# A change to a kernel

A Trainium2 kernel in raw Bass. Each change is traced through the code before it is run; then its result is given, and at the end why.

## The inputs

From the reference program:

~~~python
D_MODEL = 1024
BATCH = 1
SEQ = 512
DEPTH = 2
DEC_BATCH = 8
DEC_SEQ = 1
PAST_LEN = 1024
PAGE_SIZE = 128
N_HEADS = 16
HEAD_DIM = 64
KV_HEADS_A = 4
KV_HEADS_B = 2
G_A = N_HEADS // KV_HEADS_A
G_B = N_HEADS // KV_HEADS_B
IDX_HEADS = 8
IDX_DIM = 64
TOPK_MAX = 256
WINDOW = 128
Q_BLOCK = 128
N_BUCKETS = 32
MAX_DISTANCE = 128
D_FF = 4 * D_MODEL
ALPHA = (2 * DEPTH) ** 0.25
BETA = (8 * DEPTH) ** -0.25
N_A_LAYERS = (DEPTH + 1) // 2
N_B_LAYERS = DEPTH // 2
LN_EPS = 1e-5
NEG = -1e30
ATTN_SCALE = HEAD_DIM ** -0.5
IDX_SCALE = IDX_HEADS ** -0.5 * IDX_DIM ** -0.5
A_SIZES = [N_HEADS * HEAD_DIM, KV_HEADS_A * HEAD_DIM, KV_HEADS_A * HEAD_DIM, IDX_HEADS * IDX_DIM, IDX_DIM, IDX_HEADS]
A_IN = sum(A_SIZES)
A_SPLIT_POINTS = [int(c) for c in np.cumsum(A_SIZES)[:-1]]
B_SIZES = [N_HEADS * HEAD_DIM, KV_HEADS_B * HEAD_DIM, KV_HEADS_B * HEAD_DIM]
B_IN = sum(B_SIZES)
B_SPLIT_POINTS = [int(c) for c in np.cumsum(B_SIZES)[:-1]]
~~~

The reference program's inputs, by name, type and shape:

~~~text
x_prompt: float32 [1, 512, 1024]
x_sample: float32 [8, 1, 1024]
cache_k: float32 [1, 80, 128, 4, 64]
cache_v: float32 [1, 80, 128, 4, 64]
cache_idx_k: float32 [1, 80, 128, 64]
state_win_k: float32 [1, 8, 128, 2, 64]
state_win_v: float32 [1, 8, 128, 2, 64]
page_table: int32 [8, 8]
rel_bias_table: float32 [32, 16]
a_w_in: float32 [1, 1024, 2120]
a_w_out: float32 [1, 1024, 1024]
a_idx_ln_g: float32 [1, 64]
a_idx_ln_b: float32 [1, 64]
b_w_in: float32 [1, 1024, 1280]
b_w_out: float32 [1, 1024, 1024]
b_sink: float32 [1, 16]
ln1_g: float32 [2, 1024]
ln1_b: float32 [2, 1024]
ln2_g: float32 [2, 1024]
ln2_b: float32 [2, 1024]
mlp_w1: float32 [2, 1024, 4096]
mlp_w2: float32 [2, 4096, 1024]
~~~

## The kernel

This version passes the check below. Parts that the changes do not touch are left out, as marked.

~~~python
from contextlib import ExitStack
import math
import numpy as np
import concourse.bass as bass
from concourse import mybir
F32 = mybir.dt.float32
F32R = mybir.dt.float32r
I32 = mybir.dt.int32
ALU = mybir.AluOpType
ACT = mybir.ActivationFunctionType
AXX = mybir.AxisListType.X
P = 128
D = 1024
KT = D // P
SEQ, DB = 512, 8
TOK = SEQ + DB
TG = TOK // 2
NH, HD = 16, 64
# ... lines 19 to 24 left out
ALPHA = (2 * 2) ** 0.25
NEG = -1e30
TAKEN = -3.0e38
EPS = 1e-5
QSCALE = HD ** -0.5
ISCALE = IDXH ** -0.5 * HD ** -0.5
QT = SEQ // P
NATW = HD + IDXH + 256
PAIRS = NH // 2
A_IN, A_OUT, MLP0, B_IN, B_OUT, MLP1, U_END = 0, 14, 22, 86, 96, 104, 168
CHUNKS = 4
# ... lines 36 to 43 left out
V_HALF, V_LATE = (8, 10), (9, 11, 13, 14, 15)
# ... lines 45 to 51 left out
SEVEN = CHUNKS - 1
A11, A12, S4, A22, S3, S1, S2 = range(7)
BANK = {A12: 0, S4: 1, A22: 2, S3: 3, S1: 4, S2: 5, A11: 6}
HOME = (4, 0, 5, 1, 6, 2, 7, 3)
class Sevens:
    def __init__(self, base, layer, c):
        self.c, self.layer = c, layer
# ... lines 59 to 67 left out
    def unit(self, p, block):
        return self.first + 2 * p + (block == A22)
    def slot(self, p, block):
# ... lines 71 to 85 left out
class Turns:
    def __init__(self, blocks, n0, pb, ptb, out_hi, out_lo, by_pair=False):
# ... lines 88 to 90 left out
        else:
            for t in range(QT):
                lo, hi = blocks(t)
# ... lines 94 to 101 left out
    def heads_at(self, i):
        t, p, pairs, lo, hi = self.steps[i]
# ... lines 104 to 142 left out
def program(nc, io):
    with ExitStack() as ctx:
        words = [0]
        base = nc.sbuf_base
# ... lines 147 to 158 left out
        YA = place("YA", [P, KT, TOK], at=6 * TOK)
        SEQS = place("SEQS", [16, 640], at=12 * TOK)
        X32 = place("X32", [P, KT, TOK])
        KVX = place("KVX", [P, 2, NPG, 256], at=14 * TOK)
        xw = words[0]
        XH = place("XH", [P, KT, TOK], F32R)
        XL = place("XL", [P, KT, TOK], F32R)
# ... lines 166 to 172 left out
        SR = place("SR", [HD, 1025], at=hw + 4104)
# ... lines 174 to 177 left out
        OV = place("OV", [112, 2, 256], at=hw + 4104 + 1032)
# ... lines 179 to 187 left out
        WHI = place("WHI", [P, 2, KT, P], F32R)
        WLO = place("WLO", [P, 2, KT, P], F32R)
# ... lines 190 to 192 left out
        PTD = place("PTD", [P, NPG, P], at=rw)
        WRAW = place("WRAW", [P, 3, KT, P], at=words[0])
# ... lines 195 to 203 left out
        WN = place("WN", [P, KT, NATW])
# ... lines 205 to 208 left out
        VW = place("VW", [P, DB, P], at=ww)
        QBB = place("QBB", [P, DB * 144], at=ww + 1024)
# ... lines 211 to 223 left out
        RNH = place("RNH", [P, 8, 4, P], F32R, at=xw + 16640)
        RNL = place("RNL", [P, 8, 4, P], F32R, at=xw + 16640 + 8 * 512)
# ... lines 226 to 230 left out
        HRAW = place("HRAW", [P, 3, TG], at=kw + 1024 + 2080)
# ... lines 232 to 238 left out
        LNP = place("LNP", [P, 4, 2, KT])
# ... lines 240 to 242 left out
        WB = place("WB", [HD, P])
# ... lines 244 to 271 left out
        PS = ctx.enter_context(nc.psum_tensor("PS", [P, 8, 512], F32))
        PSF = PS[:].rearrange("p a b -> p (a b)")
# ... lines 274 to 278 left out
        raw_in = [sem("raw_in0"), sem("raw_in1")]
# ... lines 280 to 291 left out
        hi_done = sem("hi_done")
        lo_pool, lo_dve = sem("lo_pool"), sem("lo_dve")
# ... lines 294 to 330 left out
        blk_hi, blk_lo, s_sum, prod = sem("blk_hi"), sem("blk_lo"), sem("s_sum"), sem("prod")
        acc, ht_done, tl_done = sem("acc"), sem("ht_done"), sem("tl_done")
        t_one, t_raw = sem("t_one"), sem("t_raw")
        ya_init, comb, bt_back = sem("ya_init"), sem("comb"), sem("bt_back")
        def wait_product(eng, sv, p, block):
            if block in (A12, A22):
                eng.wait_ge(unit_done, sv.unit(p, block) + 1)
# ... lines 338 to 390 left out
        def _(sp):
            def load_unit(u, slot):
                sp.dma_start(WRAW[:, slot, :, :].rearrange("p k m -> p (k m)"),
                             io["wall"][bass.ds(u, 1), :, :].rearrange("o p n -> (o p) n")
                             ).then_inc(raw_in[slot], 16)
            sp.dma_start(PT[:], io["pt"]).then_inc(pt_in, 16)
            for q in range(4):
                k = slice(2 * q, 2 * q + 2)
                sp.dma_start(WN[:, k, :], io["wn"][:, k, :]).then_inc(x_in[q], 16)
                sp.dma_start(X32[:, k, :], io["xT"][:, k, :]).then_inc(x_in[q], 16)
# ... lines 401 to 416 left out
            def early(i, s):
                sp.wait_ge(lo_dve, i * 2 + (s - 1))
# ... lines 419 to 437 left out
            late = (12,) + V_HALF + V_LATE
# ... lines 439 to 453 left out
            sp.dma_start(X32[:], io["xT"]).then_inc(x_back, 16)
# ... lines 455 to 458 left out
            def later_units(i):
                for s in range(2):
                    sp.wait_ge(lo_dve, i * 2 + (s - 1 - LO_SKIP))
# ... lines 462 to 483 left out
            for g in range(2):
                for q in range(4):
# ... lines 486 to 488 left out
                    sp.dma_start(io["yT"][:, k, c], X32[:, k, c]).then_inc(outs, 16)
            sp.wait_ge(outs, 16 * (9 + 8))
        @block.gpsimd
        def _(pool):
# ... lines 493 to 499 left out
            def low_part(u, slot):
                pool.wait_ge(hi_done, u + 1)
                nc.gpsimd.tensor_tensor(WLO[:, slot], WRAW[:, slot], WHI[:, slot].bitcast(F32),
                                        ALU.subtract).then_inc(lo_pool, 1)
# ... lines 504 to 511 left out
            for u in range(POOL_LO[0], A_OUT):
                low_part(u, u % 2)
                if u < POOL_LO[0] + 4:
                    load_page(pool, 3, 4 + u - POOL_LO[0])
            load_first_values(pool, 1, numbers)
            load_values(pool, 1, numbers)
            for u in range(A_OUT, POOL_LO[1]):
                low_part(u, u % 2)
            pool.wait_ge(bt_back, 16)
            for h in range(NH):
                nc.gpsimd.tensor_tensor(BT[:, h, 256:512], BT[:, h, 256:512],
                                        CST[:, C_WIN:C_WIN + 2 * P], ALU.add
# ... lines 524 to 540 stand in the diff
            def wait_kv(n):
                pl = KV_PLACE[n]
                by_sp, by_pool, by_act = kv_wait(n)
                if by_sp:
                    pe.wait_ge(kv_sp[pl], by_sp)
                if by_pool:
                    pe.wait_ge(kv_pool[pl], by_pool)
                if by_act:
                    pe.wait_ge(kv_act[pl], by_act)
            def wait_lo(u):
                if u < POOL_LO[0]:
                    pe.wait_ge(lo_dve, u + 1)
                elif u < POOL_LO[1]:
                    pe.wait_ge(lo_pool, u + 1 - POOL_LO[0])
                else:
                    pe.wait_ge(lo_dve, u + 1 - LO_SKIP)
            def part(bank, slot, k, g, hi, lo, done=None):
                for w, parts in ((slot_hi[slot], (hi, lo)), (slot_lo[slot], (hi,))):
                    for x in parts:
                        mm = pe.matmul(PS[:, bank, 0:TG], w[:, k, :],
                                       x[:, k, TG * g:TG * g + TG],
                                       start=(k == 0 and parts == (hi, lo) and x is hi),
                                       stop=(k == KT - 1 and parts == (hi,)))
                if k == KT - 1 and done is not None:
                    mm.then_inc(done, 1)
            def first_mean(n, ev):
                pe.wait_ge(ev_dve, ev + 1)
                for g in range(2):
                    mm = pe.matmul(PS[:, 4 + g, 0:TG], ones, YA[:, 0, TG * g:TG * g + TG],
                                   start=True, stop=True)
                mm.then_inc(mp_mm, 1)
# ... lines 572 to 584 left out
            def last_units(n, b, hi, lo, ev, waits=None, first=None):
                if first:
                    first()
                for j in range(1 if first else 0, 4):
# ... lines 589 to 591 left out
                    unit(None, j % 2, hi, lo,
                         waits if j == 0 else {2: lambda: first_mean(n, ev)} if j == 1 else None)
                for j in range(4):
                    wait_lo(b + 4 + j)
                    pe.wait_ge(ev_dve, ev + 3 + j // 2)
                    for k in range(KT):
                        part(j, LAST_SLOTS[j], k, 0, hi, lo, half_done)
                for j in range(4):
                    for k in range(KT):
                        if j == 0 and k == 6:
                            stats(n, 0, ev)
                        part(4 + j, LAST_SLOTS[j], k, 1, hi, lo, unit_done)
            def first_quad(n, u, ev):
                def x_there(g, q):
                    pe.wait_ge(x_lo, 8 * n + 4 * g + q + 2)
                for q in range(4):
                    x_there(0, q)
                    for j in range(4):
                        if q == 0:
                            wait_lo(u + j)
                        for k in (2 * q, 2 * q + 1):
                            part(j, FIRST_SLOTS[j], k, 0, XH, XL)
                    if q == 1:
                        stats(n, 1, ev)
                for js, qs in ((range(4), (0, 1)), (range(2), (2, 3)), (range(2, 4), (2, 3))):
                    for q in qs:
                        x_there(1, q)
                        for j in js:
                            for k in (2 * q, 2 * q + 1):
# ... lines 621 to 634 stand in the diff
                    waits[0] = lambda: pe.wait_ge(hl_done, c * 8 + (hbase + 5))
                    return waits
                layer = hbase // 32
                def sevens(c):
                    sv = Sevens(base, layer, c)
                    ev = ev_base + 16 * c
                    lower, upper = slice(0, TG), slice(TG, TOK)
                    operand = {A11: (HH[:, 0:4, lower], HL[:, 0:4, lower]),
                               S1: (HH[:, 0:4, upper], HL[:, 0:4, upper]),
                               A12: (HH[:, 4:8, lower], HL[:, 4:8, lower]),
                               S4: (HH[:, 4:8, upper], HL[:, 4:8, upper]),
                               S3: (HHX[:, 0], HLX[:, 0]), S2: (HHX[:, 1], HLX[:, 1]),
                               A22: (HHX[:, 2], HLX[:, 2])}
                    def weights_there(p, block):
                        if block in (A12, A22):
                            pe.wait_ge(lo_dve, sv.unit(p, A22) + 1 - LO_SKIP)
                        else:
                            pe.wait_ge(blk_lo, sv.splits(p, block))
                    def bank_there(p, block):
                        q = sv.pair(p)
                        if block in (A12, S4):
                            pe.wait_ge(ev_dve, ev + 7 + 2 * p)
                        elif block in (A22, S3):
                            pe.wait_ge(ev_dve, ev + 8 + 2 * p)
                        elif block == A11 and p == 0:
# ... lines 660 to 662 left out
                        elif q:
                            pe.wait_ge(acc, 2 * q - (block == A11))
                    def hidden_block(p, block, k):
                        if p:
                            return
                        if block in (A11, S1):
# ... lines 669 to 673 left out
                    def product(p, block, ks):
                        hi, lo = operand[block]
# ... lines 676 to 679 left out
                        for k in ks:
                            hidden_block(p, block, k)
                            for w, x, first in ((RNH, hi, True), (RNH, lo, False),
                                                (RNL, hi, False)):
                                mm = pe.matmul(PS[:, bank, 0:TG], w[:, at, k, :], x[:, k, :],
                                               start=(first and k == 0), stop=(k == 3 and w is RNL))
                        if ks[-1] == 3:
                            mm.then_inc(unit_done if block in (A12, A22) else prod, 1)
# ... lines 688 to 703 left out
                for s in range(2):
                    wait_lo(base + 4 + s)
# ... lines 706 to 714 left out
            def prompt_attention(tn, ktile, vtile, between=None, masked=False, ahead=None):
                n0 = tn.n0
                def logits(i):
                    t, p, pairs, lo, hi = tn.steps[i]
# ... lines 719 to 736 left out
                    for e, g, at in tn.heads_at(i):
                        r = slice(HD * e, HD * e + HD)
                        at += tn.logits_at(i)
                        mm = pe.matmul(PSF[:, at:at + w],
# ... lines 741 to 743 left out
                    mm.then_inc(qk_mm, 1)
                def turn(i):
                    t, p, pairs, lo, hi = tn.steps[i]
# ... lines 747 to 749 left out
                    for e, g, at in tn.heads_at(i):
                        for o in range(at, at + (hi - lo) * P, P):
                            mm = pe.transpose(PSF[:, 2048 + o:2048 + o + P],
                                              tn.pb[i % 3][:, o:o + P], ident)
                    mm.then_inc(pt_mm, 1)
                def output(i):
                    t, p, pairs, lo, hi = tn.steps[i]
# ... lines 757 to 760 left out
                    for kb in range(hi - lo):
                        for e in range(2):
                            probs = tn.ptb[i % 2][:, 512 * e:512 * e + pairs * w].rearrange(
                                "p (g w) -> p g w", w=w)
                            mm = pe.matmul(PS[HD * e:HD * e + HD, 6 + i % 2, 0:pairs * P],
# ... lines 766 to 768 left out
                    mm.then_inc(o_mm, 1)
# ... lines 770 to 782 left out
            for k in range(KT):
                if k % 2 == 0:
                    pe.wait_ge(x_in[k // 2], 32)
                for t in range(5):
                    m = P if t < QT else DB
                    mm = pe.matmul(PS[0:m, t, 0:NATW], X32[:, k, t * P:t * P + m], WN[:, k, :],
                                   start=(k == 0), stop=(k == KT - 1))
                    if k == KT - 1:
                        mm.then_inc(nat_mm, 1)
# ... lines 792 to 808 left out
            def sample_scores():
# ... lines 810 to 812 left out
                for c0, c1 in spans:
                    for c in range(4):
                        mm = pe.matmul(PSF[0:HD, 2048 + c0:2048 + c1],
                                       QB[:, HD * c:HD * c + HD], IK[:, c, c0:c1],
                                       start=(c == 0), stop=(c == 3))
                    mm.then_inc(ds_mm, 1)
            def sample_sums():
                for n, (c0, c1) in enumerate(spans):
                    pe.wait_ge(ds_relu, n + 1)
                    mm = pe.matmul(PSF[:, 2048 + c0:2048 + c1], WB[:], SR[:, c0:c1],
                                   start=True, stop=True)
                mm.then_inc(ds_sum, 1)
# ... lines 825 to 830 left out
            for u in range(STATIC_UNITS):
# ... lines 832 to 850 left out
                slot = 2 * (u - 6)
# ... lines 852 to 864 left out
            for gp in range(2):
                if gp:
                    pe.wait_ge(qb_ready, 2)
                for quad in (range(0, 4), range(4, 8)):
# ... lines 869 to 871 left out
                    for c0 in (0, 512, 1024):
                        for n in quad:
# ... lines 874 to 876 left out
                            if c0 < 1024:
                                mm = pe.matmul(PSF[r, 2048 + c0:2048 + c0 + 512], q,
# ... lines 879 to 881 left out
                                if gp == 1 and c0 == 512:
                                    mm.then_inc(kv_used, 1)
                            else:
                                mm = pe.matmul(PSF[r, 3072:3073], q,
                                               UQ[:, 4 + gp, SEQ + b:SEQ + b + 1],
                                               start=False, stop=end)
            mm.then_inc(dl_mm, 1)
            def sample_out(b):
                return PS[32 * (b % 4):32 * (b % 4) + NH, 6 + b // 4, 0:256]
            def sample_values():
# ... lines 892 to 903 left out
                for quad in (range(0, 4), range(4, 8)):
                    for b in quad:
                        wait_kv(DB + b)
                    for k in range(NPG):
                        for b in quad:
                            mm = pe.matmul(sample_out(b), PTD[:, k, NH * b:NH * b + NH],
                                           kv_place(DB + b)[:, k, :], start=False,
                                           stop=(k == NPG - 1))
                            if k == NPG - 1:
                                mm.then_inc(kv_used, 1)
            pe.wait_ge(idr_ready, 1)
            def sample_a(i):
                if i == -1:
                    sample_values()
                if i == 0:
                    pe.wait_ge(ov_ev, 2)
                    for q in range(2):
                        for gp in range(2):
                            o = 256 * q + 128 * gp
                            mm = pe.transpose(PS[:, 7, o:o + 112], OV[:, q, gp * P:(gp + 1) * P],
                                              CST[0:112, 0:112])
                    mm.then_inc(do_mm, 1)
# ... lines 926 to 939 left out
            def input_tiles(j):
# ... lines 941 to 950 left out
                for k in range(k0, k0 + 4):
                    for w, parts in ((WHI, (XH, XL)), (WLO, (XH,))):
                        for x in parts:
                            for g in range(2):
                                mm = pe.matmul(PS[:, g, 0:TG], w[:, l % 2, k, :],
# ... lines 956 to 958 left out
                if k0:
                    mm.then_inc(unit_done, 1)
            def sample_b(i):
                if i == 10:
# ... lines 963 to 965 left out
                    for b in range(DB):
                        mm = pe.matmul(PS[:, 1, 0:P], QBB[:, b * P:(b + 1) * P],
                                       KW[:, b, 1:129], start=False, stop=(b == DB - 1))
                    mm.then_inc(dl_mm, 1)
# ... lines 970 to 972 left out
                if i == 13:
                    pe.wait_ge(dt_ev, 3)
                    pe.wait_ge(vwin_in, 16 * DB)
                    for b in range(DB):
                        mm = pe.matmul(PS[:, 1, P + b * NH:P + (b + 1) * NH], VW[:, b, :],
                                       PTDB[:, b * NH:(b + 1) * NH], start=True, stop=True)
                    mm.then_inc(do_mm, 1)
# ... lines 980 to 986 left out
            def first_output():
# ... lines 988 to 991 left out
                for k in range(6, KT):
                    part(0, 0, k, 0, HH, HL)
                for k in range(6, KT):
# ... lines 995 to 1002 left out
        def _(act):
            def high_part(u, slot, static=True):
                if isinstance(u, int):
                    act.wait_ge(raw_in[slot], 16 * (u // 2 + 1))
                    if u >= 2:
                        act.wait_ge(unit_done, u - 1)
                nc.scalar.activation(WHI[:, slot], WRAW[:, slot], ACT.Copy).then_inc(hi_done, 1)
            def banks(slot):
                return PS[:, 2 * slot:2 * slot + 2, 0:TG]
            def mlp(n, base, ev_base, nxt):
                layer = base // MLP1
# ... lines 1014 to 1047 stand in the diff
                def block_high(sv, p, block):
                    q, at = sv.pair(p), sv.slot(p, block)
                    if p and block != A11:
                        wait_product(act, sv, p - 1, {A12: A22, S1: S2}.get(block, block))
                    elif p > 1:
                        wait_product(act, sv, p - 2, A11)
                    if block == A11:
                        raw_there(sv, p, A11)
                        nc.scalar.activation(RNH[:, at], WRAW[:, 0, 0:4], ACT.Copy
                                             ).then_inc(blk_hi, 1)
                    elif block == A12:
                        raw_there(sv, p, A12)
                        raw_there(sv, p, A22)
                        nc.scalar.activation(RNH[:, A12:A22 + 1:A22 - A12], WRAW[:, 0:2, 4:8],
                                             ACT.Copy).then_inc(hi_done, 2)
                    elif block == S1:
                        act.wait_ge(s_sum, 3 * q + 2)
                        nc.scalar.activation(RNH[:, S1:S2 + 1], SRAW[:], ACT.Copy
                                             ).then_inc(blk_hi, 1)
                    else:
                        act.wait_ge(s_sum, 3 * q + (1 if block == S3 else 3))
# ... lines 1069 to 1087 stand in the diff
                    next_unit(base + 16 * c + 16)
                    next_unit(base + 16 * c + 17)
                for m in range(8):
                    hidden(SEVEN, m)
                    if m == 0 and layer == 0:
                        act.dma_start(BT[:, :, 256:512], bskew[:, :, 127 + 256:127 + 512]
                                      ).then_inc(bt_back, 16)
                act.wait_ge(comb, 7 * layer + 7)
                last_units(n + 1, base + 56, ev_base + 56, nxt)
            def last_units(n, b, ev, nxt):
                last = nxt == U_END
                def high(u, slot):
                    act.wait_ge(raw_in[u % 2], 16 * (u // 2 + 1))
                    nc.scalar.activation(slot_hi[slot], WRAW[:, u % 2], ACT.Copy
                                         ).then_inc(hi_done, 1)
                def square(out, src):
                    nc.scalar.activation(out, src, ACT.Square).then_inc(sq_done, 1)
                def square_half(g, j):
# ... lines 1106 to 1113 left out
                    square(SQQ[:, j % 2, :], YA[:, 4 + j, TG * g:TG * g + TG])
                def delta_square(g):
# ... lines 1116 to 1118 left out
                    nc.scalar.activation(SQS[:, TG * g:TG * g + TG], PS[:, 4 * g, 0:TG],
                                         ACT.Copy).then_inc(delta, 1)
# ... lines 1121 to 1125 left out
                def odd(g, q):
# ... lines 1127 to 1129 left out
                    nc.scalar.activation(X32[:, k, c], YA[:, k, c], ACT.Identity,
                                         scale=LNP[:, n, 0, k:k + 1],
                                         bias=LNP[:, n, 1, k:k + 1]).then_inc(x_odd, 1)
                def x_high(g, q):
# ... lines 1134 to 1139 left out
                    nc.scalar.activation(XH[:, 2 * q:2 * q + 2, c], X32[:, 2 * q:2 * q + 2, c],
                                         ACT.Copy).then_inc(x_hi, 1)
# ... lines 1142 to 1144 left out
                nc.scalar.activation(MP[:].rearrange("p (g t) -> p g t", g=2), PS[:, 4:6, 0:TG],
                                     ACT.Copy, scale=float(KT)).then_inc(mp_ev, 1)
# ... lines 1147 to 1203 left out
            def prompt_attention(tn, sink, between=None, evict=None, split=None):
                n0 = tn.n0
                def exps(i):
                    t, p, pairs, lo, hi = tn.steps[i]
# ... lines 1208 to 1216 left out
                def turned(i):
                    t, p, pairs, lo, hi = tn.steps[i]
# ... lines 1219 to 1222 left out
                    nc.scalar.activation(
                        tn.ptb[i % 2].rearrange("p (e w) -> p e w", e=2)[:, :, 0:w],
                        PS[:, 4:6, 0:w], ACT.Copy).then_inc(pt_ev, 1)
                def out_high(i):
                    t, p, pairs, lo, hi = tn.steps[i]
                    act.wait_ge(o_mm, n0 + i + 1)
                    nc.scalar.activation(
                        tn.out_hi[:, p:p + pairs, t * P:(t + 1) * P],
                        PS[:, 6 + i % 2, 0:pairs * P].rearrange("p (g q) -> p g q", q=P),
                        ACT.Copy).then_inc(o_hi, 1)
# ... lines 1233 to 1272 left out
            for u in range(STATIC_UNITS):
# ... lines 1274 to 1281 left out
                if u == 6:
# ... lines 1283 to 1288 left out
                    nc.scalar.activation(DS[:], PSF[:, 2048:2048 + 1025], ACT.Copy,
                                         scale=float(ISCALE)).then_inc(ds_ev, 1)
# ... lines 1291 to 1296 left out
                if u < 6:
                    nc.scalar.activation(UQ[:, u, :].rearrange("p (g t) -> p g t", g=2),
                                         banks(u % 2), ACT.Copy).then_inc(ev_act, 1)
# ... lines 1300 to 1303 left out
                if u == 2:
# ... lines 1305 to 1309 left out
                    nc.scalar.activation(
                        WB[:].rearrange("p (b h) -> p b h", b=DB),
                        PS[0:HD, 6, 0:DB].rearrange("p (b o) -> p b o", o=1).broadcast_to(
                            [HD, DB, NH]), ACT.Copy).then_inc(wb_ev, 1)
# ... lines 1314 to 1333 left out
            nc.scalar.activation(BT[:, :, 384:512], BT0[:], ACT.Copy).then_inc(bt_copy, 1)
# ... lines 1335 to 1338 left out
            nc.scalar.activation(PNEW[:], PS[0:DB, 6, 0:P], ACT.Copy).then_inc(dt_ev, 1)
            nc.scalar.activation(PTD[:].rearrange("p k r -> p (k r)"), PSF[:, 2048:2048 + 1024],
                                 ACT.Copy).then_inc(dt_ev, 1)
# ... lines 1342 to 1370 left out
            for j in range(4):
                act.wait_ge(unit_done, B_IN + j + 1)
                nc.scalar.activation(UQ[:, 4 + j, :].rearrange("p (g t) -> p g t", g=2),
                                     quad_banks(j), ACT.Copy,
                                     scale=QSCALE if j >= 2 else 1.0).then_inc(ev_act, 1)
# ... lines 1376 to 1379 left out
            nc.scalar.activation(NAT[0:DB, 4, 0:P], PS[0:DB, 5, 0:P], ACT.Copy).then_inc(vt_ev, 1)
            def query_evict(j):
                if j % 2 and j < 12:
                    l = 4 + j // 2
                    act.wait_ge(unit_done, B_IN + l + 1)
                    nc.scalar.activation(UQ[:, 4 + l, :].rearrange("p (g t) -> p g t", g=2),
                                         banks(0), ACT.Copy, scale=QSCALE).then_inc(ev_act, 1)
# ... lines 1387 to 1389 left out
            def sample_b(i):
# ... lines 1391 to 1395 left out
                if i == 12:
                    act.wait_ge(dt_mm, 2)
                    nc.scalar.activation(PTDB[:], PS[:, 1, 0:P], ACT.Copy).then_inc(dt_ev, 1)
# ... lines 1399 to 1410 left out
        def _(dve):
# ... lines 1412 to 1417 left out
            def low_part(u, slot):
                if isinstance(u, int):
                    dve.wait_ge(hi_done, u + 1)
                V.tensor_tensor(WLO[:, slot], WRAW[:, slot], WHI[:, slot].bitcast(F32),
                                ALU.subtract).then_inc(lo_dve, 1)
            def banks(slot):
                return PS[:, 2 * slot:2 * slot + 2, 0:TG]
            def mlp(n, base, ev_base, nxt):
                sq0 = 0 if base == MLP0 else 32
                layer = sq0 // 32
                halves = (slice(0, TG), slice(TG, TOK))
                def square(c, m, out):
                    src = quad_banks(m) if c == 0 and m < 4 else banks(m % 2)
                    if sq0 + 8 * c + m:
                        dve.wait_ge(hl_done, sq0 + 8 * c + m)
                    dve.wait_ge(relu_done, sq0 + 8 * c + m + 1)
                    V.tensor_tensor(out, RL[:].rearrange("p (g t) -> p g t", g=2),
                                    src, ALU.mult).then_inc(ev_dve, 1)
                def hidden_low(c, j, src):
                    m = j if c == SEVEN else HOME[j]
                    dve.wait_ge(hh_done, sq0 + 8 * c + j + 1)
                    V.tensor_tensor(HL[:, m, :].rearrange("p (g t) -> p g t", g=2), src,
# ... lines 1440 to 1446 stand in the diff
                    g, m = SEVEN * layer + c, HOME[j]
                    done = ev_base + 16 * c + j + 1
                    if m >= 4:
# ... lines 1450 to 1455 stand in the diff
                    if 4 * g + m:
                        dve.wait_ge(tl_done, 4 * g + m)
                    square(c, j, HRAW[:, 0:3:2, :])
                    dve.wait_ge(ev_dve, done)
                    V.tensor_tensor(HRAW[:, 1, :], HRAW[:, 2, :], HRAW[:, 0, :], ALU.subtract
                                    ).then_inc(t_one, 1)
                    after(V.tensor_tensor(TRAW[:, 0, :], HRAW[:, 2, :], S32[:, halves[1]],
                                          ALU.subtract))
                    after(V.tensor_tensor(TRAW[:, 1, :], HRAW[:, 0, :], TRAW[:, 0, :],
# ... lines 1465 to 1474 stand in the diff
                    q = sv.pair(p)
                    a12, a22 = WRAW[:, 0, 4:8], WRAW[:, 1, 4:8]
                    if block == S3:
                        u = sv.unit(p, A22)
                        dve.wait_ge(raw_in[u % 2], 16 * (u // 2 + 1))
                        dve.wait_ge(raw_in[(u - 1) % 2], 16 * ((u - 1) // 2 + 1))
                        if q:
                            dve.wait_ge(blk_lo, 4 * q)
                        V.tensor_tensor(WRAW[:, 2, 0:4], WRAW[:, 1, 0:4], WRAW[:, 0, 0:4],
                                        ALU.subtract).then_inc(s_sum, 1)
                    elif block == S1:
                        dve.wait_ge(s_sum, 3 * q + 1)
                        V.tensor_tensor(SRAW[:].rearrange("p s k m -> p s (k m)"),
                                        WRAW[:, 1:3, 0:4].rearrange("p s k m -> p s (k m)"),
                                        a22.rearrange("p (o k) m -> p o (k m)", o=1).broadcast_to(
                                            [P, 2, 4 * P]), ALU.add).then_inc(s_sum, 1)
                    else:
                        dve.wait_ge(s_sum, 3 * q + 2)
                        V.tensor_tensor(WRAW[:, 2, 4:8], a12, SRAW[:, 1], ALU.subtract
                                        ).then_inc(s_sum, 1)
                def block_low(sv, p, block):
                    at = sv.slot(p, block)
                    if block == A12:
                        both = slice(A12, A22 + 1, A22 - A12)
                        dve.wait_ge(hi_done, sv.unit(p, A22) + 1)
                        V.tensor_tensor(RNL[:, both], WRAW[:, 0:2, 4:8], RNH[:, both].bitcast(F32),
                                        ALU.subtract).then_inc(lo_dve, 2)
                        return
                    dve.wait_ge(blk_hi, sv.splits(p, block))
                    if block == S1:
                        at, src = slice(S1, S2 + 1), SRAW[:]
                    else:
                        src = {A11: WRAW[:, 0, 0:4], S4: WRAW[:, 2, 4:8], S3: WRAW[:, 2, 0:4]}[block]
                    V.tensor_tensor(RNL[:, at], src, RNH[:, at].bitcast(F32), ALU.subtract
                                    ).then_inc(blk_lo, 1)
                def take(sv, p, block):
                    last = {A12: S4, A22: S3, S1: S2}.get(block, block)
                    wait_product(dve, sv, p, block)
                    wait_product(dve, sv, p, last)
                    src = PS[:, BANK[block]:BANK[last] + 1, 0:TG]
                    if block in (A12, A22):
                        to = YA[:, 2 * p + (block == A22), :].rearrange("p (g t) -> p g t", g=2)
                    else:
                        to = SUM1[:, p:p + 1, :] if block == A11 else SUM56[:, p]
                    if sv.c == 0 and block in (A11, S1):
                        ins = V.tensor_copy(to, src)
                    else:
                        ins = V.tensor_tensor(to, to, src, ALU.add)
# ... lines 1523 to 1556 stand in the diff
                            if more:
                                block_low(sv, p + 1, A11)
                                weight_sum(sv, p + 1, S3)
                                weight_sum(sv, p + 1, S1)
                            else:
                                low_part(first, 0)
                            take(sv, p, A12)
                            if more:
                                weight_sum(sv, p + 1, S4)
                            else:
                                low_part(first + 1, 1)
                        if more:
                            block_low(sv, p + 1, A12)
                        take(sv, p, A22)
                        if more:
                            block_low(sv, p + 1, S4)
                            block_low(sv, p + 1, S3)
                        take(sv, p, S1)
                        if more:
                            block_low(sv, p + 1, S1)
                for m in range(8):
                    next_low(SEVEN, m)
                    square(SEVEN, m, s32)
                    hidden_low(SEVEN, m, s32)
                    y11, y12 = YA[:, 0::2, halves[0]], YA[:, 0::2, halves[1]]
                    y21, y22 = YA[:, 1::2, halves[0]], YA[:, 1::2, halves[1]]
                    sum5, sum6 = SUM56[:, :, 0, :], SUM56[:, :, 1, :]
                    steps = ((sum6, SUM1[:]), (y11, SUM1[:]), (y21, y22), (sum5, sum6),
                             (y21, sum6), (y12, sum5), (y22, sum5))
                    if m < len(steps):
                        if m:
                            dve.wait_ge(comb, 7 * layer + m)
                        to, more = steps[m]
                        V.tensor_tensor(to, to, more, ALU.add).then_inc(comb, 1)
                dve.wait_ge(comb, 7 * layer + 7)
                dve.wait_ge(hl_done, sq0 + 32)
                last_units(n, base + 56, ev_base + 56, False, nxt)
            def last_units(n, b, ev, residual, nxt):
                last = nxt == U_END
                def low(u, slot):
                    dve.wait_ge(hi_done, u + 1)
                    V.tensor_tensor(slot_lo[slot], WRAW[:, u % 2], slot_hi[slot].bitcast(F32),
                                    ALU.subtract).then_inc(lo_dve, 1)
                def halves(ap):
                    return ap.rearrange("p (g t) -> p g t", g=2)
                def shift(k0, k1):
                    y = YA[:, k0:k1, :]
                    mp = MP[:].rearrange("p (o t) -> p o t", o=1).broadcast_to([P, k1 - k0, TOK])
                    if residual:
                        ins = V.scalar_tensor_tensor(out=y, in0=X32[:, k0:k1, :],
# ... lines 1607 to 1625 left out
                def add_y(k, c):
                    dve.wait_ge(ys_done, sums[0])
                    V.tensor_tensor(YS[:, c], YS[:, c], YA[:, k, c], ALU.add).then_inc(ys_done, 1)
# ... lines 1629 to 1646 left out
                def centre(g, q):
# ... lines 1648 to 1651 left out
                    V.tensor_tensor(y, y, d, ALU.subtract).then_inc(dev, 1)
# ... lines 1653 to 1670 left out
                def x_low(g, q):
# ... lines 1672 to 1676 left out
                    V.tensor_tensor(XL[:, k, c], X32[:, k, c], XH[:, k, c].bitcast(F32),
                                    ALU.subtract).then_inc(x_lo, 1)
# ... lines 1679 to 1700 left out
                V.tensor_tensor(YS[:], YA[:, 0, :], YA[:, 1, :], ALU.add).then_inc(ys_done, 1)
# ... lines 1702 to 1777 left out
            def prompt_attention(tn, sink, between=None, split=None):
                n0 = tn.n0
                def softmax_in(i):
                    t, p, pairs, lo, hi = tn.steps[i]
# ... lines 1782 to 1789 left out
                    for j, (e, g, at) in enumerate(tn.heads_at(i)):
# ... lines 1791 to 1794 left out
                        ins = V.tensor_tensor_reduce(out=tn.pb[i % 3][:, at:at + w],
                                                     in0=PSF[:, lg:lg + w], in1=add,
                                                     scale=1.0, scalar=TAKEN,
# ... lines 1798 to 1809 left out
                def normalise(i):
                    t, p, pairs, lo, hi = tn.steps[i]
# ... lines 1812 to 1820 left out
                def out_low(i):
                    t, p, pairs, lo, hi = tn.steps[i]
# ... lines 1823 to 1848 left out
            V.tensor_tensor(XL[:], X32[:], XH[:].bitcast(F32), ALU.subtract).then_inc(x_lo, 1)
# ... lines 1850 to 2093 left out
def kernel(**inputs):
# ... lines 2095 to 2104 left out
    parts = [w_unit_list(wa, tiles(o_qi, 4) + tiles(o_k, 2) + q_a),
# ... lines 2106 to 2170 left out
~~~

## The check

Each version is built for the chip and then run in the instruction-level simulator with its race detector on. The run must end, and the outputs must be finite and agree with the reference within bounds. A version can fail by a data race, a semaphore race, a deadlock, NaN or inf, wrong values, a read of memory that it has not written, or a refusal by the build. The simulator fills memory that was never written with NaN and refuses most reads of bytes that still belong to an earlier tile.

## Change 1, to the kernel above

~~~diff
--- before.py
+++ after.py
@@ -524,17 +524,19 @@
                                         ).then_inc(bwin, 1)
         @block.tensor
         def _(pe):
-            def unit(u, slot, hi, lo, waits=None):
+            def unit(u, slot, hi, lo, waits=None, apart=False):
+                w_hi, w_lo = (RNH, RNL) if apart else (WHI, WLO)
                 for k in range(KT):
                     if waits and k in waits:
                         waits[k]()
-                    for w, parts in ((WHI, (hi, lo)), (WLO, (hi,))):
+                    for w, parts in ((w_hi, (hi, lo)), (w_lo, (hi,))):
+                        tile = w[:, S1 + k // 4, k % 4, :] if apart else w[:, slot, k, :]
                         for x in parts:
                             for g in range(2):
-                                mm = pe.matmul(PS[:, 2 * slot + g, 0:TG], w[:, slot, k, :],
+                                mm = pe.matmul(PS[:, 2 * slot + g, 0:TG], tile,
                                                x[:, k, TG * g:TG * g + TG],
-                                               start=(k == 0 and w is WHI and x is hi),
-                                               stop=(k == KT - 1 and w is WLO))
+                                               start=(k == 0 and w is w_hi and x is hi),
+                                               stop=(k == KT - 1 and w is w_lo))
                     if u == A_OUT - 1 and k == KT // 2 - 1:
                         mm.then_inc(x_used, 1)
                 mm.then_inc(unit_done, 1)
@@ -621,14 +623,20 @@
                                 part(4 + j, FIRST_SLOTS[j], k, 1, XH, XL, unit_done)
             def mlp(n, base, ev_base):
                 hbase = 0 if base == MLP0 else 32
-                def two(j, hi, lo, waits=None):
+                def two(j, apart=False):
                     for s in range(2):
                         pe.wait_ge(lo_dve, j + (s + base + 1 - LO_SKIP))
                         pe.wait_ge(ev_dve, j + (s + ev_base - 1))
-                        unit(None, s, hi, lo, waits if s == 0 else None)
+                        unit(None, s, XH, XL, apart=apart and s == 1)
                 def first_half(c, i0):
-                    with pe.Fori(i0, 4) as i:
-                        two(c * 16 + i * 2, XH, XL)
+                    if c < SEVEN:
+                        if i0 < 3:
+                            with pe.Fori(i0, 3) as i:
+                                two(c * 16 + i * 2)
+                        two(c * 16 + 6, apart=True)
+                    else:
+                        with pe.Fori(i0, 4) as i:
+                            two(c * 16 + i * 2)
                 def hidden_there(c):
                     waits = {k: (lambda k=k: pe.wait_ge(hl_done, c * 8 + (hbase + k + 1)))
                              for k in (5, 6, 7)}
@@ -1014,34 +1022,44 @@
                 def next_unit(u):
                     act.wait_ge(raw_in[u % 2], 16 * (u // 2 + 1))
                     high_part(None, u % 2)
-                def rectify(c, m):
+                def rectify(c, m, amid=None):
                     u = base + 16 * c + m
                     src = quad_banks(m) if c == 0 and m < 4 else banks(m % 2)
                     act.wait_ge(unit_done, u + 1)
-                    if m < 6 and not (c == 0 and m < 4) or c == SEVEN:
+                    if m < 5 and not (c == 0 and m < 4) or c == SEVEN:
                         next_unit(u + 2)
                     nc.scalar.activation(RL[:].rearrange("p (g t) -> p g t", g=2),
                                          src, ACT.Relu).then_inc(relu_done, 1)
+                    if amid:
+                        amid()
                     act.wait_ge(ev_dve, ev_base + 16 * c + m + 1)
                 def hidden(c, m):
                     rectify(c, m)
                     nc.scalar.activation(HH[:, m, :], S32[:], ACT.Copy).then_inc(hh_done, 1)
-                def hidden_sevens(c, j):
+                def hidden_sevens(c, j, amid=None, late=None):
                     g, m = SEVEN * layer + c, HOME[j]
-                    rectify(c, j)
+                    rectify(c, j, amid)
                     if m >= 4:
                         nc.scalar.activation(HH[:, m, :], S32[:], ACT.Copy).then_inc(hh_done, 1)
                         return
                     act.wait_ge(t_one, 4 * g + m + 1)
                     nc.scalar.activation(HH[:, m, :].rearrange("p (g t) -> p g t", g=2),
                                          HRAW[:, 0:2, :], ACT.Copy).then_inc(hh_done, 1)
+                    if late:
+                        late()
                     act.wait_ge(t_raw, 4 * g + m + 1)
                     nc.scalar.activation(HHX[:, :, m, :], TRAW[:], ACT.Copy).then_inc(ht_done, 1)
-                def start_sums(k):
+                def start_sums(g, *ks):
+                    c = slice(TG * g, TG * g + TG)
                     act.wait_ge(x_new, 8 * n + 8)
                     act.wait_ge(x_odd, 8 * n + 8)
-                    nc.scalar.activation(YA[:, k:k + 2, :], X32[:, k:k + 2, :], ACT.Copy,
-                                         scale=float(ALPHA)).then_inc(ya_init, 1)
+                    for k in ks:
+                        nc.scalar.activation(YA[:, k:k + 2, c], X32[:, k:k + 2, c], ACT.Copy,
+                                             scale=float(ALPHA)).then_inc(ya_init, 1)
+                def last_of_eight(u):
+                    act.wait_ge(raw_in[u % 2], 16 * (u // 2 + 1))
+                    nc.scalar.activation(RNH[:, S1:S2 + 1].rearrange("p s k m -> p (s k) m"),
+                                         WRAW[:, u % 2], ACT.Copy).then_inc(hi_done, 1)
                 def raw_there(sv, p, block):
                     u = sv.unit(p, block)
                     act.wait_ge(raw_in[u % 2], 16 * (u // 2 + 1))
@@ -1069,19 +1087,22 @@
                         nc.scalar.activation(RNH[:, at],
                                              WRAW[:, 2, 0:4] if block == S3 else WRAW[:, 2, 4:8],
                                              ACT.Copy).then_inc(blk_hi, 1)
-                for k in range(0, KT, 2):
-                    start_sums(k)
                 for c in range(SEVEN):
                     sv = Sevens(base, layer, c)
+                    amid, late = {}, {}
+                    if c == 0:
+                        amid = {0: lambda: start_sums(0, 0, 2, 4), 1: lambda: start_sums(0, 6)}
+                        amid[1] = lambda: (start_sums(0, 6), start_sums(1, 0, 2))
+                        late[1] = lambda: start_sums(1, 4, 6)
+                    amid[4] = lambda: last_of_eight(base + 16 * c + 7)
+                    late[5] = lambda: block_high(sv, 0, A11)
+                    amid[7] = lambda: block_high(sv, 0, S1)
                     for j in range(8):
-                        if j == 6:
-                            block_high(sv, 0, A11)
                         if j == 7:
                             block_high(sv, 0, A12)
                             block_high(sv, 0, S4)
                             block_high(sv, 0, S3)
-                            block_high(sv, 0, S1)
-                        hidden_sevens(c, j)
+                        hidden_sevens(c, j, amid.get(j), late.get(j))
                     for p in range(1, 4):
                         for block in (A11, A12, S4, S3, S1):
                             block_high(sv, p, block)
@@ -1440,7 +1461,7 @@
                                     HH[:, m, :].bitcast(F32).rearrange("p (g t) -> p g t", g=2),
                                     ALU.subtract).then_inc(hl_done, 1)
                 def next_low(c, m):
-                    if m < 6 and not (c == 0 and m < 4) or c == SEVEN:
+                    if m < 5 and not (c == 0 and m < 4) or c == SEVEN:
                         low_part(base + 16 * c + m + 2, m % 2)
                 s32 = S32[:].rearrange("p (g t) -> p g t", g=2)
                 def hidden_sevens(c, j, amid=None):
@@ -1450,6 +1471,8 @@
                         if j >= 2 or g:
                             dve.wait_ge(t_raw, 4 * g + m - 4)
                         square(c, j, s32)
+                        if amid:
+                            amid()
                         dve.wait_ge(ev_dve, done)
                         hidden_low(c, j, s32)
                         return
@@ -1465,10 +1488,12 @@
                                           ALU.subtract))
                     V.tensor_tensor(TRAW[:, 2, :], S32[:, halves[0]], TRAW[:, 1, :],
                                     ALU.subtract).then_inc(t_raw, 1)
+                    hidden_low(c, j, HRAW[:, 0:2, :])
                     if amid:
                         amid()
-                    hidden_low(c, j, HRAW[:, 0:2, :])
                     dve.wait_ge(ht_done, 4 * g + m + 1)
+                    if c == 0 and m == 0:
+                        dve.wait_ge(ya_init, 8 * layer + 8)
                     V.tensor_tensor(HLX[:, :, m, :], TRAW[:], HHX[:, :, m, :].bitcast(F32),
                                     ALU.subtract).then_inc(tl_done, 1)
                 def weight_sum(sv, p, block):
@@ -1523,34 +1548,40 @@
                     ins.then_inc(ev_dve if block in (A12, A22) else acc, 1)
                 for c in range(SEVEN):
                     sv = Sevens(base, layer, c)
-                    def rest_of_first():
-                        block_low(sv, 0, S3)
-                        block_low(sv, 0, S1)
+                    def last_of_eight():
+                        u = base + 16 * c + 7
+                        dve.wait_ge(hi_done, u + 1)
+                        both = slice(S1, S2 + 1)
+                        V.tensor_tensor(RNL[:, both].rearrange("p s k m -> p (s k) m"),
+                                        WRAW[:, u % 2],
+                                        RNH[:, both].bitcast(F32).rearrange(
+                                            "p s k m -> p (s k) m"),
+                                        ALU.subtract).then_inc(lo_dve, 1)
+                    amid = {4: last_of_eight, 5: lambda: block_low(sv, 0, A11),
+                            7: lambda: block_low(sv, 0, S1)}
                     for j in range(8):
                         next_low(c, j)
-                        if j == 1 and c == 0:
-                            dve.wait_ge(ya_init, 4 * layer + 4)
                         if j == 4 and c == 0:
                             after(V.tensor_tensor(YA[:, 1::2, halves[0]], YA[:, 1::2, halves[0]],
                                                   YA[:, 1::2, halves[1]], ALU.subtract))
                         if j == 6:
-                            block_low(sv, 0, A11)
                             weight_sum(sv, 0, S3)
                             weight_sum(sv, 0, S1)
                         if j == 7:
                             weight_sum(sv, 0, S4)
                             block_low(sv, 0, A12)
                             block_low(sv, 0, S4)
-                        hidden_sevens(c, j, rest_of_first if j == 7 else None)
+                            block_low(sv, 0, S3)
+                        hidden_sevens(c, j, amid.get(j))
                     for p in range(4):
                         more = p < 3
                         first = base + 16 * c + 16
                         if p == 0:
                             block_low(sv, 1, A11)
                             weight_sum(sv, 1, S3)
+                            take(sv, 0, A12)
                             weight_sum(sv, 1, S1)
                             weight_sum(sv, 1, S4)
-                            take(sv, 0, A12)
                             take(sv, 0, A11)
                         else:
                             take(sv, p, A11)
~~~

### Trace

1. The diff, in order.
- PE `unit`: `apart` takes weights from `RNH`/`RNL` slots 5 and 6 instead of `WHI`/`WLO[:, 1]`; PSUM banks are unchanged.
- PE `two`/`first_half`: for `c < SEVEN` the pair 6, 7 leaves the Fori, and unit 7 is `apart`.
- ACT `rectify`: `m < 6` becomes `m < 5`, with an `amid` hook; `hidden_sevens` gains `amid` and `late`.
- ACT `start_sums`: split by token half, eight `ya_init` increments per layer, moved into j = 0 and j = 1 of c = 0.
- ACT `last_of_eight`: writes `RNH[:, 5:7]`, `hi_done` +1.
- ACT loop: A11 split at late[5], S1 split at amid[7].
- DVE `next_low`: `m < 5`. `hidden_sevens`: hooks, `hidden_low` ahead of `amid`, and the `ya_init` wait moved to just before the first `HLX` write.
- DVE loop: `last_of_eight` writes `RNL[:, 5:7]`, splits move, and `take(sv, 0, A12)` moves up two places.

2. Shapes. `RNH` is [P, 8, 4, P], so `RNH[:, S1:S2 + 1]` regrouped is [P, 8, P], equal to `WRAW[:, u % 2]`. Unit base+16c+7 is odd (base 22 or 104), so raw slot 1. PE reads `w[:, S1 + k // 4, k % 4, :]`: k = 0 gives (5,0), k = 3 (5,3), k = 4 (6,0), k = 7 (6,3). That matches the flattening. `start` fires on k = 0, `w_hi`, `hi`, once per bank; banks 2 and 3 receive separate groups. The operands stay in SBUF.

3. Is every unit split exactly once and in order? For c = 1, m = 0..4 give units 2..6, then amid[4] gives 7. Units 0 and 1 come from `next_unit(base + 16 * c + 16)` and `+ 17` of the previous chunk. For c = 0 only m = 4 gives unit 6, then 7; the old condition also began there at 6. `block_high(A12)` adds 2 for units 8 and 9 at j = 7, so `hi_done` stays in unit order. DVE makes the same sequence on `lo_dve`, with `dve.wait_ge(hi_done, u + 1)`. PE waits at j = 16c+6, s = 1: `lo_dve` base+16c+8-LO_SKIP, exactly unit 7. For c = SEVEN both sides keep all m and PE keeps Fori(i0, 4). The counts close.

4. Can ACT's write of RNH 5 and 6 at j = 4 hit readers? The last old readers on PE are products S1 and S2 of the previous chunk, issued before unit 0 of this one. `act.wait_ge(unit_done, u + 1)` at m = 4 waits for unit 4. By the Trainium skill's TensorE page, matmuls start and complete in program order, so those products are over. Units 0 to 3 of c = 0, whatever `FIRST_SLOTS` names, are over as well. `RNL` follows through the `hi_done` wait.

5. Can S1's split overwrite unit 7's weights too early? Before the change S1 was split before `hidden_sevens(c, 7)`, which would now be wrong. It is now at amid[7], after `act.wait_ge(unit_done, u + 1)` with u = base+16c+7, hence after unit 7. DVE's `block_low(S1)` waits on `blk_hi` raised after that. Both second writes are ordered behind unit 7's reads.

6. Order of `blk_hi` and `blk_lo`. ACT: A11 at late[5], S4 and S3 before j = 7, S1 at amid[7]. DVE: A11 at amid[5], S4, S3, S1. The order matches the old one, so `splits` keeps its values. `s_sum` stays S3, S1, S4. HOME[1] and HOME[5] are 0 and 2, below 4, so their `late` calls run. HOME[4] = 6 takes the short path, whose DVE branch now calls `amid`.

7. Does a cycle arise at j = 4? ACT raises `relu_done`, then splits unit 7 and waits for `ev_dve`. DVE squares on `relu_done`, raises `ev_dve`, then waits for `hi_done`. ACT needs only the raw load of unit 7, for which raw slot 1 was freed by unit 5's low part. No cycle.

8. j = 5: DVE raises `t_one` and `t_raw`, does `hidden_low` on `hh_done`, then waits on `blk_hi`. ACT raises `hh_done`, splits A11 (raw unit 8, whose slot was freed by unit 6's low part at m = 4), then waits for `t_raw`. All are reachable. j = 7: ACT needs `s_sum` 3q+3, given by DVE before its `block_low(A12)`; ACT then raises `blk_hi` for S3, `relu_done`, and S1 needs 3q+2. No cycle.

9. Raw slots. `block_low(A12)` raises `lo_dve` and frees slots 0 and 1. The A11 high and low reads, the three sums and the A12/A22 reads have happened by then. The later S3 and S1 low parts read `WRAW[:, 2]` and `SRAW`. `weight_sum(sv, 1, S3)` still waits on `blk_lo` 4q, after S1's low part. Closed.

10. Moving `take(sv, 0, A12)` before the S1 and S4 sums for pair 1: it waits on pair 0's products, whose weights are already split. Could PE's unprinted order put pair 1's product first? The bank for pair 1's A11 waits `acc` 2q-1, raised by `take(A11)`, which in the passing order already followed `take(A12)`. So pair 0's A12 could not depend on it. Nothing in pair 0 needs pair 1's sums.

11. `start_sums`. Calls are (0; 0,2,4), (0; 6), (1; 0,2), (1; 4,6): 3+1+2+2 = 8 increments, covering every k and both halves. Reassigning `amid[1]` leaves the version with both parts. DVE waits 8*layer+8, reached at j = 1 (m = 0), before the YA subtraction at j = 4 and before every `take`. Other waits on `ya_init`, if any, are in lines left out.

12. Does `X32` share bytes with a scratch buffer written earlier than the new wait? The old wait stood ahead of all of j = 1, including the `HRAW` and `TRAW` writes; the new one precedes only `HLX`. `HRAW` is at `kw + 1024 + 2080`, and `kw`, `TRAW`, `HHX`, `HLX` have their placements left out. `KVX` at `14 * TOK` uses a literal rather than `kw`. The printed lines show no overlap of `HRAW` or `TRAW` with X32. If `HHX` overlaps, ACT's own reads precede its write on a strict FIFO queue, but the former chain through DVE's wait is gone. This stays open as a risk; no printed line makes it a fault.

13. `hidden_low` earlier: it reads `HRAW[:, 0:2]` and `HH`, gated by `hh_done`. The next `HRAW` write waits on `tl_done`, later in the same queue. S32's next write waits on `hl_done` and `relu_done`. In the S32 path `amid` only delays `hidden_low`. Closed.

14. WHI slot 1 now idles from unit 5 until unit base+16c+17, so its rewrite has more room. `two` lost its `hi, lo, waits` arguments; the printed callers are all updated, and others would lie in lines left out.

15. Weighing: counts, reuse of the borrowed slots and all waits close. The riskiest new access is S1's split over unit 7's borrowed weights, closed by `act.wait_ge(unit_done, u + 1)` ahead of `amid()`. What remains is the unseen placement around X32 and the later `ya_init` wait, which would be a data race. The forecast is a pass.

Verdict before the run: it passes the check (chance of passing: 80 in 100).

### Result

The version passed the check. It also gave the right result on a Trainium2 chip.

## Why change 1 passed

A near version failed with a data race:

~~~text
RaceCondition: Single-core race (core 0)
WRITE(WRAW_83) without proper synchronization with prior op READ(WRAW_83) which is DVE instruction #630, but this WRITE is only synchronized with DVE instructions through #629. The current op is SDMA packets on HWDGE queue of SP (qSPDynamicHW) engines 0,1,2,3,4,5,6,7,8,9,10,11,12,13,14,15 (#143 on engine 0).
Prior Instruction I-14390 : DVE TensorTensor wait:S[s_sum]>=5 out=[dt.float32@WRAW_83_set+2560:[[3072, 128], [1, 512]]] in=[dt.float32@WRAW_83_set+512:[[3072, 128], [1, 512]], dt.float32@SRAW_115_set+512:[[1024, 128], [1, 512]]] op=AluOpType.subtract  update:S[s_sum]++1
[cut]
~~~

From that version to this one:

~~~diff
--- before.py
+++ after.py
@@ -1582,4 +1582,5 @@
                             take(sv, 0, A12)
                             weight_sum(sv, 1, S1)
+                            weight_sum(sv, 1, S4)
                             take(sv, 0, A11)
                         else:
@@ -1598,6 +1599,4 @@
                         if more:
                             block_low(sv, p + 1, A12)
-                        if p == 0:
-                            weight_sum(sv, 1, S4)
                         take(sv, p, A22)
                         if more:
~~~

The tightest place is pair 1's `weight_sum(sv, 1, S4)` in the DVE chunk loop. It reads `a12`, that is `WRAW[:, 0, 4:8]`, while SP reloads that slot once `lo_dve` is high enough: `sp.wait_ge(lo_dve, i * 2 + (s - 1 - LO_SKIP))`. Those increments for pair 1 come from `block_low(sv, p + 1, A12)`, which ends in `.then_inc(lo_dve, 2)`. So every DVE read of raw slots 0 and 1 must be issued before it.

Here the S4 sum stands in the `p == 0` branch, between `weight_sum(sv, 1, S1)` and `take(sv, 0, A11)`, ahead of `block_low(A12)`. DVE is strict FIFO (the Trainium skill's TensorE page), and the message counts DVE work "through #629" as ordered.

The near version put the sum after `block_low(A12)`. Its message fits exactly: wait `s_sum` >= 5 is 3q + 2 with q = 1, the input at +512 is `WRAW[:, 0, 4:8]`, and the output at +2560 is `WRAW[:, 2, 4:8]`. The SP write was ordered only through #629, likely that `block_low`, and not behind #630. The rule comes from the code and the message: the increment that frees a slot must follow its last read.

The borrowed `RNH` slots hold because `block_high(sv, 0, S1)` runs after `act.wait_ge(unit_done, u + 1)` for unit 7.

The trace in hindsight. The forecast was right. Step 9 decided the near version's risk: it says `block_low(A12)` frees slots 0 and 1 after "the three sums", which is what the printed order gives. It did not quote pair 1's `weight_sum(sv, 1, S4)`, and step 10, which took up the moved `take(sv, 0, A12)`, looked at products, banks and whether pair 0 needs pair 1's sums, not at the raw slots. The last step named the borrowed slots instead, a real risk correctly closed by step 5.



Step 12 rested on left-out placements. The pass settles for the simulator that the later `ya_init` wait causes no detected race, and the chip run gave the right result. Steps 4, 11 and 14 touched left-out lines too (`FIRST_SLOTS`, other `ya_init` waits, other callers); the pass shows no fault there.

To carry over. When takes and weight sums are reordered around a low-part split whose semaphore lets a DMA refill the raw slot, check that every read of that slot on the engine is issued before the splitting instruction that carries the increment.
